# A change to a kernel

A Trainium2 kernel in raw Bass. Each change is traced through the code before it is run; then its result is given, and at the end why.

## The inputs

From the reference program:

~~~python
D_MODEL = 1024
BATCH = 1
SEQ = 512
DEPTH = 2
HEAD_DIM = 64
RET_HEADS = 8
DIL_HEADS = 8
SB_HEADS = D_MODEL // HEAD_DIM
RET_WIDTH = RET_HEADS * HEAD_DIM
DIL_WIDTH = DIL_HEADS * HEAD_DIM
SB_WIDTH = SB_HEADS * HEAD_DIM
HYB_IN = 4 * RET_WIDTH + 3 * DIL_WIDTH
D_FF = 2816
BLOCK = 128
RET_CHUNK = 128
RET_ROPE_THETA = 10000.0
ROPE_THETA = 500000.0
ROPE_DIM = HEAD_DIM // 4
DILATED_PATTERNS = ((128, 1), (512, 4), (2048, 16))
NORM_EPS = 1e-6
GN_EPS = 1e-5
N_EVEN = (DEPTH + 1) // 2
N_ODD = DEPTH // 2
MIX_WIDTH = D_MODEL
POOL_WIDTH = D_MODEL // 2
POOL_WINDOWS = (2, 4, 8, 16)
POOL_GROUPS = len(POOL_WINDOWS)
POOL_GC = POOL_WIDTH // POOL_GROUPS
NSA_HEADS = (MIX_WIDTH - POOL_WIDTH) // HEAD_DIM
KV_GROUPS = 2
HEADS_PER_GROUP = NSA_HEADS // KV_GROUPS
N_BRANCH = 3
CMP_LEN = 32
CMP_STRIDE = 16
SEL_LEN = 64
SEL_TOPN = 16
WINDOW = 512
Q_BLOCK = 128
D_FF_2 = 4 * D_MODEL
ROPE_THETA_2 = 10000.0
EPS = 1e-6
NEG = -1e30
FORCED_SCORE = 1e4
def setup_inputs(seed=0):
    out = dict(first_inputs(seed))
    for name, value in second_inputs(seed + 1).items():
        if name != "x":
            out[name + "_2"] = value
    return out
def setup_inputs(seed=0):
    import zlib
    import numpy as np
    out = dict(_drawn_inputs(seed))
    spreads = {}
    factors = {'ffn1_norm': 3.903,
     'ffn2_norm': 5.185,
     'ret_gn': 6.666,
     'final_norm': 2.67,
     'b_mod_2': 2.736,
     'norm1_2': 6.794,
     'q_norm_2': 8.0,
     'k_norm_2': 8.0}
    for name, (base, spread) in spreads.items():
        noise = np.random.default_rng([zlib.crc32(name.encode()), seed]).standard_normal(out[name].shape)
        drawn = base * np.exp(spread * noise) if base else spread * noise
        out[name] = __import__('jax').numpy.asarray(drawn.astype(out[name].dtype))
    for name, factor in factors.items():
        out[name] = (out[name] * factor).astype(out[name].dtype)
    return out
~~~

## The kernel

This version passes the check below. Parts that the changes do not touch are left out, as marked.

~~~python
from contextlib import ExitStack
import numpy as np
import concourse.bass as bass
from concourse import mybir
P = 128
SEQ = 512
D = 1024
KC = D // P
TB = SEQ // P
HD = 64
DEPTH = 2
D_FF = 2816
D_FF_2 = 4096
RET_W = 512
SLAB = 2048
# ... lines 16 to 30 left out
    at = 0
# ... lines 32 to 49 left out
        self.slab = 0
        self.proj = 0
        self.outp = 0
        self.outs = 0
# ... lines 54 to 59 left out
        self.order = range(KC)
# ... lines 61 to 75 left out
        self.sb = 0
# ... lines 77 to 81 left out
        self.oq = 0
# ... lines 83 to 105 left out
def hybrid_stack_kernel(nc, A, out, stop=None):
    def slab_cols(w, c0, c1):
        return ("cols", w, c0, c1)
    phases = []
# ... lines 110 to 116 left out
    for l in range(L):
        ffn(3 * l, wslice("ffn1_w_in", l), wslice("ffn1_w_out", l))
        phases.append(("norm", 3 * l + 1, None, None))
        if l % 2 == 0:
# ... lines 121 to 139 left out
            phases.append(("projV", w, [3072], 0))
            phases.append(("dilated", A["hyb_w_out"][0], ("projV", w, [3328], 1)))
            phases.append(("outp", A["hyb_w_out"][0], 4, 2, ("one",), "att"))
        else:
            w = A["sb_w_in"][0]
            phases.append(("projT", w, [0, 256, 1024], 8, HD ** -0.5))
            phases.append(("projV", w, [2048, 2304], 0))
# ... lines 147 to 153 stand in the diff
        phases.append(("mods", l))
        phases.append(("norm", 7 + 2 * l, (l, 0), 6 if l == 0 else None))
# ... lines 156 to 166 left out
        phases.append(("nsa", l, [1536], ("projV", w, [1536], 0), wslice("w_out_2", l), ("mod", l, 2)))
        phases.append(("outp", wslice("w_out_2", l), 4, 2, ("mod", l, 2), "att"))
        phases.append(("norm", 8 + 2 * l, (l, 3), None))
        for half in range(2):
            phases.append(("proj", "relu2", [("row", wslice("w_ff1_2", l), half * FF2_HALF * P)] * (FF2_HALF // 2)))
            phases.append(("outp", wslice("w_ff2_2", l), half * FF2_HALF, FF2_HALF // 2, ("mod", l, 5), "act"))
    if stop is not None:
# ... lines 174 to 180 stand in the diff
    with ExitStack() as ctx:
        place = [16512]
        def sb(name, shape, dt=F32, at=None):
            words = int(np.prod(shape[1:]))
            offset = place[0] if at is None else at
            t = nc.alloc_sbuf_tensor_at(name, shape, dt, offset=offset)
            if at is None:
                place[0] += (words * 4 + 31) // 32 * 32
            return t
        def sem(name):
            return ctx.enter_context(nc.semaphore(name))
        xT = sb("xT", [P, KC, SEQ])
        raw = sb("raw", [P, 2, SLAB])
        w_hi = sb("w_hi", [P, 2, SLAB], F32R)
        w_lo = sb("w_lo", [P, 2, SLAB], F32R)
        h_at = place[0]
# ... lines 197 to 202 stand in the diff
        a_lo = sb("a_lo", [P, 2, 2 * SEQ], F32R)
        stage_at = place[0]
# ... lines 205 to 207 left out
        m_in = sb("m_in", [P, 2, D])
# ... lines 209 to 222 left out
        sb_scr_lo = sb("sb_scr_lo", [P, 12 * SEQ], F32R, at=scr_at)
# ... lines 224 to 239 left out
        ps = ctx.enter_context(nc.psum_tensor("ps", [P, 8, SEQ], F32))
# ... lines 241 to 248 left out
        for name in [
            "in_loaded", "first_loaded", "first_hi", "first_lo", "zeroed", "consts_loaded", "bank_done", "bcast_done", "gate_normed", "norm_chain", "x_final", "w_hi_done",
            "w_lo_done", "slab_used", "evac_act", "evac_dve", "a_hi_done", "a_lo_done", "up_normed", "x_ready",
            "sq_done", "sums_done", "sums_copied", "ssq_done", "rms_done", "rstd_done", "h_full", "u_used", "gm_joined", "scaled", "pool_loaded", "h_hi_done", "h_lo_done", "rope_cos",
            "rope_rot", "rope_sin", "rope_done", "hn_sq", "hn_sum", "hn_ms", "hn_rms", "hn_chain", "hn_bcast",
            "hn_done", "dv_half", "ff_scaled", "bias_col", "bias_done", "dec_loaded", "ret_s", "ret_p", "ret_o", "ret_copy", "ret_mean", "ret_cen", "ret_gate",
            "ret_y", "att_s", "att_max", "att_exp", "att_t", "att_pt", "att_o", "att_rec", "att_r", "att_rc", "att_w",
# ... lines 256 to 262 stand in the diff
            s[name] = sem(name)
        w_loaded = [sem("w_loaded_even"), sem("w_loaded_odd")]
# ... lines 265 to 268 left out
        def load_slab(sp, i, e, fill):
            if not isinstance(i, int) or i >= 2:
                sp.wait_ge(s["w_lo_done"], i - 1)
            for dst, src in fill(raw[:, e % 2]):
                sp.dma_start(dst, src).then_inc(w_loaded[e % 2], 16)
        def split_hi(eng, i, e):
            eng.wait_ge(w_loaded[e % 2], i * 16 + (32 - 16 * (e % 2)))
            if not isinstance(i, int) or i >= 2:
                eng.wait_ge(s["slab_used"], i - 1)
            eng.copy(w_hi[:, e % 2], raw[:, e % 2]).then_inc(s["w_hi_done"], 1)
        def split_lo(eng, i, e):
            eng.wait_ge(s["w_hi_done"], i + 1)
            eng.tensor_tensor(w_lo[:, e % 2], raw[:, e % 2], w_hi[:, e % 2].bitcast(F32),
                              ALU.subtract).then_inc(s["w_lo_done"], 1)
        def part_hi(eng, i, part, parts):
            if part == 0:
                eng.wait_ge(w_loaded[i % 2], i * 16 + (32 - 16 * (i % 2)))
                eng.wait_ge(s["slab_used"], i - 1)
# ... lines 287 to 299 left out
        def run_steps(eng, c, n, last, step):
            full = n if not last else max(n - 2, 0)
# ... lines 302 to 304 left out
        def update_order(c):
            b = 4 + 2 * (c.proj % 2)
            return [0, b, b + 1] + [d for d in range(1, KC) if d not in (b, b + 1)]
        THREE = ((0, 0), (0, 1), (1, 0))
        def proj_piece_T(pe, e, bank, piece, inc, soon=None):
            wbuf, hbuf = (w_hi, w_lo), (h_hi, h_lo)
# ... lines 311 to 352 left out
        def pe_first_proj(pe, c):
# ... lines 354 to 358 left out
            def chunk(i, k):
                bank = 4 + 2 * (c.proj % 2)
                wbuf, hbuf = (w_hi, w_lo), (h_hi, h_lo)
# ... lines 362 to 422 left out
        def pe_proj(pe, c, n, kind):
# ... lines 424 to 429 left out
            s0, q0 = c.slab, c.proj
            def step(j, e):
                pe.wait_ge(s["w_lo_done"], j + (s0 + 1))
                if not isinstance(j, int) or q0 + j >= 2:
                    pe.wait_ge(s["evac_act"], j + (q0 - 1))
                    pe.wait_ge(s["evac_dve"], j + (q0 - 1))
                bank = 4 + 2 * ((q0 + e) % 2)
                if kind == "G":
                    wbuf, hbuf = (w_hi, w_lo), (h_hi, h_lo)
                    for k in range(KC):
                        for m, (a, b) in enumerate(THREE):
                            mm = pe.matmul(ps[0:24, bank], wbuf[a][:, (s0 + e) % 2, k * 256:k * 256 + 24], hbuf[b][:, k],
                                           start=(k == 0 and m == 0), stop=(k == KC - 1 and m == 2))
                    mm.then_inc(s["slab_used"], 1)
                    return
                if kind == "T":
                    soon, c.soon = c.soon, None
                    proj_piece_T(pe, s0 + e, bank, 0, False, soon)
                    if c.mid:
                        c.mid()
                        c.mid = None
                    proj_piece_T(pe, s0 + e, bank + 1, 1, True)
                    return
                width = 256
                wbuf, hbuf = (w_hi, w_lo), (h_hi, h_lo)
                for t in range(TB):
                    o = ps[:, bank + t // 2, (t % 2) * 256:(t % 2) * 256 + width]
                    for k in range(KC):
                        for m, (a, b) in enumerate(THREE):
                            mm = pe.matmul(o, hbuf[b][:, k, t * P:(t + 1) * P],
                                           wbuf[a][:, (s0 + e) % 2, k * 256:k * 256 + width],
                                           start=(k == 0 and m == 0), stop=(k == KC - 1 and m == 2))
                    if t == 0 and c.mid:
                        c.mid()
                        c.mid = None
                    elif t == 1 and c.soon:
                        c.soon()
                        c.soon = None
                mm.then_inc(s["slab_used"], 1)
# ... lines 469 to 479 left out
        def dense_T(pe, c, n):
            for _ in range(n):
# ... lines 482 to 485 left out
                wbuf, hbuf = (w_hi, w_lo), (h_hi, h_lo)
# ... lines 487 to 497 left out
        def pe_next_half(pe, c):
            wbuf, hbuf = (w_hi, w_lo), (h_hi, h_lo)
            for j, kind in enumerate("TTVVTT"):
                pe.wait_ge(s["w_lo_done"], c.slab + 1)
                e = c.slab % 2
                for part in range(2):
# ... lines 504 to 512 left out
                    for t in (0,) if kind == "T" else (2 * part, 2 * part + 1):
                        for k in range(KC):
                            for m, (a, b) in enumerate(THREE):
# ... lines 516 to 524 left out
                                if ticks == 48:
                                    mm.then_inc(s["slab_used" if part else "nh_mm"], 1)
# ... lines 527 to 529 left out
        def advance(fill, n):
            for _ in range(n):
                next(fill, None)
        def pe_out_half(pe, c, banks=(2, 3)):
            nb = len(banks)
            wbuf, hbuf = (w_hi, w_lo), (h_hi, h_lo)
            for d in range(KC):
                if d % 4 == 0:
                    pe.wait_ge(s["w_lo_done"], c.slab + 1)
                if d == 0:
                    pe.wait_ge(s["oq_lo"], 4 * (c.oq // KC + 1))
                if d >= nb:
                    pe.wait_ge(s["oq_x"], c.oq - nb + 1)
                for k in range(4):
                    at = k * SEQ + (d % 4) * P
                    for m, (a, b) in enumerate(THREE):
                        mm = pe.matmul(ps[:, banks[d % nb]], wbuf[a][:, c.slab % 2, at:at + P], hbuf[b][:, 4 + k],
                                       start=(k == 0 and m == 0), stop=(k == 3 and m == 2))
                        if k == 3 and m == 2:
                            mm.then_inc(s["slab_used" if d % 4 == 3 else "oq_mm"], 1)
# ... lines 550 to 555 stand in the diff
            for n, (ks, pair) in enumerate(((range(4, KC), 0), (range(4, KC), 1), (range(4), 0), (range(4), 1))):
                for k in ks:
                    for t in (2 * pair, 2 * pair + 1):
                        for m, (a, b) in enumerate(THREE):
# ... lines 560 to 566 left out
                            elif k == ks[-1] and t % 2 == 1 and m == 2 and n == 3:
                                mm.then_inc(s["slab_used"], 1)
                                c.slab += 1
                                c.proj += 1
                            yield
        POOL_UNITS = (0, 1, 3, 4)
# ... lines 573 to 578 stand in the diff
            def products(e, half, d, first, final):
                for m, (a, b) in enumerate(THREE):
                    at = half * D + d * P
                    mm = pe.matmul(ps[:, d], wbuf[a][:, (s0 + e) % 2, at:at + P],
                                   abuf[b][:, (r0 + e) % 2, half * SEQ:(half + 1) * SEQ],
                                   start=(first and m == 0), stop=(final and m == 2))
                return mm
# ... lines 586 to 591 stand in the diff
            if after == "att":
                last_banks = (4, 5)
# ... lines 594 to 603 stand in the diff
            pe.wait_ge(s["evac_dve"], c.proj - 1)
            for d in range(KC):
                if d not in last_banks:
                    products(0, 0, d, True, False)
            pe.wait_ge(s["evac_act"], c.proj)
            pe.wait_ge(s["evac_dve"], c.proj)
# ... lines 610 to 618 stand in the diff
                mm = products(0, 1, d, False, False)
            mm.then_inc(s["slab_used"], 1)
            def step(j, e):
                begin(j)
                for half in range(2):
                    for d in range(KC):
                        mm = products(e, half, d, False, False)
                mm.then_inc(s["slab_used"], 1)
            first_then_pairs(pe, 1, n - 1, step)
            begin(n - 1)
            for d in update_order(c):
                products(n - 1, 0, d, False, False)
                mm = products(n - 1, 1, d, False, True)
                mm.then_inc(s["slab_used" if d == update_order(c)[-1] else "bank_done"], 1)
# ... lines 633 to 636 left out
        def beside_proj(eng, c, n, last, step_work, split, a_split=None):
            s0, q0 = c.slab, c.proj
            def step(j, e, more, after=False):
                now = (lambda: split(eng, j + (s0 + 2), s0 + e)) if more else None
                step_work(j, e, 4 + 2 * ((q0 + e) % 2), None if after else now)
                if after and more:
                    now()
# ... lines 644 to 658 left out
        def a_split_hi(eng, c, j, e, ahead=0):
            if not isinstance(j, int) or j >= 2:
                eng.wait_ge(s["slab_used"], j + (c.slab - 1))
            src = a_chunks(c, j)
# ... lines 663 to 668 stand in the diff
            r = (c.outp + e) % 2
            eng.tensor_tensor(a_lo[:, r].rearrange("p (a t) -> p a t", a=2), src,
                              a_hi[:, r].bitcast(F32).rearrange("p (a t) -> p a t", a=2),
                              ALU.subtract).then_inc(s["a_lo_done"], 1)
        def beside_outp(eng, c, n, last, split, a_split, begun):
            s0 = c.slab
            if begun == "mix":
                a_split(eng, c, 0, 0)
                a_split(eng, c, 1, 1)
            elif begun == "att":
                eng.wait_ge(s["att_y"], c.yt)
# ... lines 680 to 686 stand in the diff
                if ahead:
                    a_split(eng, c, j + 2, e)
                if more:
                    split(eng, j + (s0 + 2), s0 + e)
# ... lines 691 to 697 stand in the diff
        def pe_rope(pe, c, xs, rot):
            for i, (x, o) in enumerate(xs):
# ... lines 700 to 704 left out
        def dve_rope(eng, c, xs, cos, sin, tmp):
            for i, (x, o) in enumerate(xs):
# ... lines 707 to 716 left out
                eng.tensor_tensor(x, xc, xs_, ALU.add).then_inc(s["rope_done"], 1)
# ... lines 718 to 732 left out
        def dve_hn_factor(eng, c, m, w, col, upto=None, eps=EPS):
# ... lines 734 to 931 left out
        def link(eng, ins, also=None):
# ... lines 933 to 939 left out
        def _(sp):
# ... lines 941 to 956 left out
            def load(n, fill):
                s0 = c.slab
                lo = min(max(0, 2 - s0), n)
                for j in range(lo):
                    if s0 + j > 0:
                        load_slab(sp, s0 + j, s0 + j, lambda dst: fill(dst, j))
                    if s0 + j == 1:
                        sp.dma_start(consts[:, :], A["consts"]).then_inc(s["consts_loaded"], 16)
                first_then_pairs(sp, lo, n, lambda j, e: load_slab(sp, j + s0, s0 + e, lambda dst: fill(dst, j)))
                c.slab += n
            decays_asked = False
            for pi, ph in enumerate(phases):
# ... lines 969 to 993 left out
                elif ph[0] in ("nsa", "dilated") or ph[:2] == ("stick", 1):
                    if ph[0] in ("nsa", "dilated"):
# ... lines 996 to 1000 left out
                        load(1, fill)
                    w_out = {"nsa": lambda: ph[4], "dilated": lambda: ph[1], "stick": lambda: ph[2]}[ph[0]]()
                    for col in (0, SEQ):
                        def fill(dst, j):
                            d3 = dst.rearrange("p (k n) -> p k n", n=SEQ)
# ... lines 1006 to 1011 stand in the diff
                        return [(d3[:, a * 4:a * 4 + 4, 0:24], rows(ph[1])[:, a * 4:a * 4 + 4, 1792:1816])
                                for a in range(2)]
                    load(1, fill)
                elif ph[0] == "rope" and not decays_asked:
                    decays_asked = True
                    sp.wait_ge(s["x_ready"], KC * sum(q[0] == "outp" for q in phases[:pi]))
                    sp.dma_start(scr[:, 0:8], A["decays"].rearrange("h p t -> p h t")).then_inc(s["dec_loaded"], 16)
                elif ph[0] == "nsa_pre" and ph[2] == 0:
                    l = ph[1]
                    before = phases[:pi]
                    sp.wait_ge(s["x_ready"], KC * sum(q[0] == "outp" for q in before))
                    for g in range(2):
                        rows_g = slice(g * HD, g * HD + HD)
                        sp.dma_start(scr[rows_g, 4:12].rearrange("p a t -> p (a t)").rearrange("p (b l o) -> p b l o", b=2, l=CMP_LEN),
                                     A["cmp_w1_2"][l].rearrange("b (l d) o -> d b l o", d=HD)).then_inc(s["cm_w"], 16)
                        sp.dma_start(w2[rows_g], A["cmp_w2_2"][l].rearrange("b d o -> d b o")).then_inc(s["cm_w"], 16)
                elif ph[0] == "nsa_pre" and ph[2] == 1:
                    sp.wait_ge(s["scaled"], 2 * (ph[1] + 1))
                    sp.dma_start(pool_w, A["pool_w_2"][ph[1]].rearrange("g c d -> c g d")).then_inc(s["pool_loaded"], 16)
            sp.wait_ge(s["x_ready"], KC * sum(ph[0] == "outp" for ph in phases))
            sp.dma_start(out, xT[:, :, :]).then_inc(s["stored"], 16)
# ... lines 1033 to 1074 left out
        SB_W = 2 * SEQ + 2 * P
# ... lines 1076 to 1085 left out
        def sb_lo(u, o):
            pair, J = sb_unit(u)
            if u >= 16 and pair % 2:
                home = (h_hi, h_lo)[o][:, :, :].rearrange("p a t -> p (a t)")
                at = sb_at[J]
# ... lines 1091 to 1096 stand in the diff
            return nbuf[:, o, 0:W] if u % 2 == 0 else act[:, 20 + o, 0:W]
        def sb_bank(u, o):
# ... lines 1099 to 1108 left out
        def nh_ticks(step, after_b):
            return 32 + 13 * step + (13 if after_b else 7)
        def nh_ended(step):
# ... lines 1112 to 1118 stand in the diff
                "p (l n) -> p l n", n=N_CMP)
        def evac_projection(ph, i, bank, mine):
# ... lines 1121 to 1134 left out
        def beside_projection(eng, c, ph, last, split, mine, name, next_ph=None, only=None):
            for i in range(len(ph[2])) if only is None else [only]:
                eng.wait_ge(s["slab_used"], c.slab + 1)
# ... lines 1138 to 1153 left out
                elif c.first_scaled and mine == 1:
                    eng.wait_ge(s["rstd_done"], c.rstds)
                    for piece in range(2):
                        dst, src = evac_projection(ph, i, bank, piece)
# ... lines 1158 to 1161 left out
                elif c.first_scaled:
                    l = c.rewrites - 1
                    eng.wait_ge(s["bias_col"], 32)
                    for piece in range(2):
                        dst, _ = evac_projection(ph, i, bank, piece)
# ... lines 1167 to 1170 left out
                elif not c.deferred:
                    dst, src = evac_projection(ph, i, bank, mine)
                    (eng.copy if mine == 0 else eng.tensor_copy)(dst, src).then_inc(s[name], 1)
                elif ph[0] in ("projT", "retention") and mine == 1:
                    eng.wait_ge(s["rstd_done"], c.rstds)
                    for piece in range(2):
                        dst, src = evac_projection(ph, i, bank, piece)
# ... lines 1178 to 1180 left out
                elif ph[0] == "projV" and mine == 0:
                    eng.wait_ge(s["rstd_done"], c.rstds)
                    for b in range(TB):
                        dst, src = evac_projection(ph, i, bank, b // 2)
# ... lines 1185 to 1206 left out
        def _(pe):
# ... lines 1208 to 1212 left out
            for ph in phases:
# ... lines 1214 to 1309 left out
                elif ph[0] == "stick":
# ... lines 1311 to 1313 left out
                    if half == 0:
                        pe.wait_ge(s["evac_act"], c.proj - 2)
                        pe.wait_ge(s["evac_dve"], c.proj - 2)
# ... lines 1317 to 1323 stand in the diff
                        pair, J = sb_unit(v)
                        if half == 0 and v >= 2:
                            pe.wait_ge(s["sb_exp"], 2 * (u - 1))
                        elif half and v < 2:
                            pe.wait_ge(s["sb_exp"], 2 * (u - 1))
                        elif half and v == 2:
                            pe.wait_ge(s["sb_y"], 4)
                        elif half:
                            pe.wait_ge(s["sb_exp"], 2 * (u - 2))
                        if half and v % 4 == 0:
                            pe.wait_ge(s["nh_t"], (6, 6, 7, 8)[pair])
# ... lines 1335 to 1360 left out
                    def sb_o(v):
# ... lines 1362 to 1364 left out
                        if J == 3 and half == 0 and pair >= 2:
                            pe.wait_ge(s["sb_y"], pair - 1)
                        elif J == 3 and half:
                            pe.wait_ge(s["nh_t"], 7)
                            pe.wait_ge(s["sb_y"], pair)
# ... lines 1370 to 1376 left out
                    for v in range(17):
# ... lines 1378 to 1381 left out
                        if v < 16:
                            if half == 0:
                                if v == 0:
                                    wait_projections(pe, c)
# ... lines 1386 to 1400 stand in the diff
                elif ph[0] == "nsa":
                    l = ph[1]
# ... lines 1403 to 1413 left out
                    pe.wait_ge(s["cb_w"], l + 1)
                    for g in range(2):
# ... lines 1416 to 1418 left out
                        tr.then_inc(s["cb_t"], 1)
                    wait_projections(pe, c)
                    for g in range(2):
                        pe.wait_ge(s["cb_pt"], 2 * l + g + 1)
# ... lines 1423 to 1508 left out
        def _(eng):
# ... lines 1510 to 1516 left out
            for pi, ph in enumerate(phases):
                last = pi == last_slabs
# ... lines 1519 to 1570 left out
                elif ph[0] == "proj":
# ... lines 1572 to 1594 left out
                    if c.proj == 0:
                        eng.activation(c_act[:, :], PR("c", 0, KC), ACT.Silu).then_inc(s["mod_silu"], 1)
                    c.relus = c.proj - c.swiglus
                    beside_proj(eng, c, n, last, work, split_hi, a_split_hi)
                    if ph[1] == "swiglu":
                        c.swiglus += n
                    else:
                        c.ffs += n
# ... lines 1603 to 1609 stand in the diff
                    if c.pending_split and phases[pi + 1:] and phases[pi + 1][0] == "proj":
                        c.pending_split()
                        c.pending_split = None
                elif ph[0] in ("projT", "projV", "projG"):
                    beside_projection(eng, c, ph, last, split_hi, 0, "evac_act", phases[pi + 1][0])
# ... lines 1615 to 1631 left out
                elif ph[0] == "dilated":
# ... lines 1633 to 1637 left out
                    def hook(i):
                        if i == 2:
                            take_late(c)
                        elif 3 <= i < 7:
# ... lines 1642 to 1645 left out
                            if i == 6:
                                eng.wait_ge(s["slab_used"], c.slab)
                                for b in range(TB):
                                    dst, src = evac_projection(ph[2], 0, 2, b // 2)
# ... lines 1650 to 1657 left out
                elif ph[0] == "stick":
                    half = ph[1]
                    u0, s0 = 16 * half, c.slab
# ... lines 1661 to 1701 left out
                    for v in range(16):
# ... lines 1703 to 1706 left out
                        if half == 0:
                            for p in nh_ended(v):
                                if 4 <= p < 8:
                                    if p == 4:
                                        eng.wait_ge(s["bias_done"], 2)
                                    if p % 2:
                                        eng.wait_ge(s["slab_used"], s0 + p // 2 + 1)
                                    else:
                                        eng.wait_ge(s["nh_mm"], p // 2 + 1)
# ... lines 1716 to 1719 left out
                                    ins.then_inc(s["nh_v"], 1)
                                if p % 2:
                                    split_hi(eng, s0 + p // 2 + 2, s0 + p // 2)
                        else:
                            if v == 1:
                                eng.wait_ge(s["slab_used"], s0)
                                split_hi(eng, s0 + 1, s0 + 1)
# ... lines 1727 to 1743 stand in the diff
                    wait_projections(eng, c)
                    eng.preload_act_table_set("exp_and_others")
                    for half in range(2):
                        eng.wait_ge(s["cb_sub"], 2 * l + half + 1)
                        p = p_cmp[:, 2 * half:2 * half + 2, :, 0:N_CMP]
                        eng.activation(p, p, ACT.Exp, scale=HD ** -0.5).then_inc(s["cb_exp"], 1)
                    beside_projection(eng, c, ph[3], last, None, 0, "evac_act")
                    for g in range(2):
                        eng.wait_ge(s["cb_t"], 2 * l + g + 1)
                        eng.copy(scr[:, 4 + g], ps[:, 2 + g]).then_inc(s["cb_pt"], 1)
                    for j in range(2):
                        eng.wait_ge(s["cb_mix"], 4 * l + 3 + j)
                        eng.copy(act[:, 6 + j], ps[:, 6 + j]).then_inc(s["cb_y"], 1)
                    c.base = 4
                    def hook(i):
                        if i in POOL_UNITS:
                            g = POOL_UNITS.index(i)
                            eng.wait_ge(s["pl_mm"], 4 * l + g + 1)
                            eng.mul(h_hi[:, 4 + g], ps[:, 2 + g % 2], PR("pool_scale", 4 * l + g)).then_inc(s["oq_hi"], 1)
# ... lines 1763 to 1807 left out
        def _(eng):
# ... lines 1809 to 1811 left out
            def accumulate(g, src, col, width=D, rows_of=1):
                def load_rows(k):
                    dst = m_in[:, k % 2, 0:width]
                    if rows_of > 1:
                        dst = dst.rearrange("p (l c) -> p l c", l=rows_of)
# ... lines 1817 to 1835 left out
                        eng.tensor_tensor(acc, acc, rows_in, ALU.add).then_inc(s["mod_add"], 1)
# ... lines 1837 to 1922 left out
        def _(eng):
# ... lines 1924 to 1938 left out
            for pi, ph in enumerate(phases):
                last = pi == last_slabs
                if ph[0] == "norm":
# ... lines 1942 to 1950 left out
                    def low(i, k):
# ... lines 1952 to 1993 left out
                    if not c.deferred:
# ... lines 1995 to 2000 left out
                        def full(i):
# ... lines 2002 to 2006 left out
                        def low(i):
# ... lines 2008 to 2028 left out
                elif ph[0] == "proj":
                    def work(j, e, bank, split):
# ... lines 2031 to 2033 left out
                        if ph[1] == "swiglu":
# ... lines 2035 to 2041 left out
                            dst = act[:, bass.ds(j, 1), :].rearrange("p a t -> p (a t)")
                            eng.tensor_tensor(dst, st[:, 0:SEQ], st[:, SEQ:], ALU.mult).then_inc(s["evac_dve"], 1)
                        else:
                            eng.wait_ge(s["slab_used"], j + (c.slab + 1))
# ... lines 2046 to 2050 left out
                            dst = act[:, bass.ds(j * 2, 2), :]
                            st = st.rearrange("p (a t) -> p a t", a=2)
                            eng.tensor_tensor(dst, st, st, ALU.mult).then_inc(s["evac_dve"], 1)
# ... lines 2054 to 2059 left out
                    beside_proj(eng, c, n, last, work, split_lo, a_split_lo)
                    if ph[1] == "swiglu":
                        c.swiglus += n
# ... lines 2063 to 2069 stand in the diff
                    def update(i, ph=ph, order=c.order, base=base, slabs=c.slab):
                        d = order[i]
                        if ph[4][0] in ("half", "one"):
# ... lines 2073 to 2076 left out
                        if i < KC - 1:
                            eng.wait_ge(s["bank_done"], base + i + 1)
                        else:
                            eng.wait_ge(s["slab_used"], slabs)
                        eng.scalar_tensor_tensor(xT[:, d], ps[:, d], g, xT[:, d], ALU.mult, ALU.add
                                                 ).then_inc(s["x_ready"], 1)
# ... lines 2083 to 2170 left out
                elif ph[0] == "stick":
                    half = ph[1]
                    u0, s0 = 16 * half, c.slab
# ... lines 2174 to 2217 left out
                    def sb_y(pair):
                        eng.wait_ge(s["sb_o"], 4 * (pair + 1))
                        eng.tensor_copy(act[:, y_at + pair % 4], ps[:, sb_obank(pair)]).then_inc(s["sb_y"], 1)
                    def next_half_T(p):
                        if p % 2:
                            eng.wait_ge(s["slab_used"], (s0 - 6 if half else s0) + p // 2 + 1)
                        else:
                            eng.wait_ge(s["nh_mm"], p // 2 + 1)
                        at = q_at + p if p < 4 else k_at + p - 8
                        eng.scalar_tensor_tensor(act[:, at], ps[:, 6 + p % 2], HD ** -0.5 if p < 4 else 1.0, rstd[:, :],
                                                 ALU.mult, ALU.mult).then_inc(s["nh_t"], 1)
                    def out_part(d):
                        if d % 4 == 3:
                            eng.wait_ge(s["slab_used"], s0 + d // 4 + 1)
                        else:
# ... lines 2233 to 2238 stand in the diff
                    for v in range(17):
# ... lines 2240 to 2251 stand in the diff
                        if v < 16 and half == 0:
                            for p in nh_ended(v):
                                if p < 4 or p >= 8:
                                    next_half_T(p)
                                if p % 2:
                                    split_lo(eng, s0 + p // 2 + 2, s0 + p // 2)
                        elif v < 16:
                            if v == 1:
                                split_lo(eng, s0 + 1, s0 + 1)
                            if v in (2, 3):
                                for g in (2 * v - 4, 2 * v - 3):
                                    eng.wait_ge(s["oq_hi"], 4 * (c.oq // KC) + g + 1)
# ... lines 2264 to 2282 stand in the diff
                    wait_projections(eng, c)
                    mx, den = cm_s[:, 0], cm_s[:, 1]
# ... lines 2285 to 2296 left out
                    for half in range(2):
                        h2 = slice(2 * half, 2 * half + 2)
                        eng.tensor_tensor(pc[:, h2], pc[:, h2], blocks(mx)[:, h2].unsqueeze(3).to_broadcast([P, 2, 8, N_CMP]),
                                          ALU.subtract).then_inc(s["cb_sub"], 1)
                    eng.wait_ge(s["cb_exp"], 2 * (l + 1))
# ... lines 2302 to 2313 left out
                        eng.tensor_copy(act[:, 4 + j], ps[:, 4 + j]).then_inc(s["cb_o"], 1)
# ... lines 2315 to 2386 left out
        at, width = CONST_COLS[name]
# ... lines 2388 to 2471 left out
def kernel(**inputs):
# ... lines 2473 to 2476 left out
    A = {n: nc.dram_tensor(f"in_{n}", a.shape, mybir.dt.from_np(a.dtype), kind="ExternalInput").ap()
# ... lines 2478 to 2482 left out
~~~

## The check

Each version is built for the chip and then run in the instruction-level simulator with its race detector on. The run must end, and the outputs must be finite and agree with the reference within bounds. A version can fail by a data race, a semaphore race, a deadlock, NaN or inf, wrong values, a read of memory that it has not written, or a refusal by the build. The simulator fills memory that was never written with NaN and refuses most reads of bytes that still belong to an earlier tile.

## Change 1, to the kernel above

~~~diff
--- before.py
+++ after.py
@@ -147,7 +147,7 @@
             phases.append(("projT", w, [1280], 14, None))
             phases.append(("stick", 0, w, [512, 768, 2560, 2816, 1536, 1792]))
             phases.append(("stick", 1, A["sb_w_out"][0]))
-            phases.append(("outp", A["sb_w_out"][0], 4, 2, ("one",), "stick"))
+            phases.append(("outp", A["sb_w_out"][0], 6, 1, ("one",), "stick"))
         ffn(3 * l + 2, wslice("ffn2_w_in", l), wslice("ffn2_w_out", l))
     for l in range(L):
         w = wslice("w_in_2", l)
@@ -174,7 +174,7 @@
         phases = phases[:stop]
     def slabs_of(ph):
         return {"proj": lambda: len(ph[2]), "outp": lambda: ph[3], "projT": lambda: len(ph[2]),
-                "projV": lambda: len(ph[2]), "projG": lambda: 1, "nsa": lambda: 3, "dilated": lambda: 3, "stick": lambda: 6 if ph[1] == 0 else 2,
+                "projV": lambda: len(ph[2]), "projG": lambda: 1, "nsa": lambda: 3, "dilated": lambda: 3, "stick": lambda: 6 if ph[1] == 0 else 3,
                 "retention": lambda: len(ph[2])}.get(ph[0], lambda: 0)()
     N_SLABS = sum(slabs_of(ph) for ph in phases)
     last_slabs = max(i for i, ph in enumerate(phases) if slabs_of(ph))
@@ -197,6 +197,7 @@
         h_hi = sb("h_hi", [P, KC, SEQ], F32R)
         h_lo_at = place[0]
         h_lo = sb("h_lo", [P, KC, SEQ], F32R)
+        om_y = sb("om_y", [P, 4, SEQ], F32R, at=place[0])
         act = sb("act", [P, FF_CHUNKS, SEQ])
         scr_at = place[0]
         a_hi = sb("a_hi", [P, 2, 2 * SEQ], F32R)
@@ -256,7 +257,7 @@
             "att_y", "sb_z", "sb_abs", "sb_e", "sb_ln", "sb_sp", "sb_msk", "sb_high", "sb_low", "sb_sum",
             "sb_cut", "sb_a", "sb_exp", "sb_o", "sb_y", "pl_sum", "pl_tail", "pl_x", "pl_mm", "gate_t",
             "gate_sig", "cm_w", "cm_kp", "cm_h", "cm_act", "cm_o", "cm_k", "kd_copy", "cb_s", "cb_sm",
-            "cb_sub", "cb_exp", "cb_t", "cb_pt", "cb_mix", "cb_o", "cb_w", "cb_y", "nh_mm", "nh_t", "nh_v", "oq_hi", "oq_lo", "oq_mm", "oq_x", "mod_silu", "mod_mul", "mod_add", "mod_red",
+            "cb_sub", "cb_exp", "cb_t", "cb_pt", "cb_mix", "cb_o", "cb_w", "cb_y", "nh_mm", "nh_t", "nh_v", "oq_hi", "oq_lo", "oq_mm", "oq_x", "om_hi", "om_lo", "om_mm", "om_x", "y6_hi", "y6_lo", "mod_silu", "mod_mul", "mod_add", "mod_red",
             "mod_row", "mod_col", "mod_bias", "gmod_one", "gmod_done", "stored", "dve_chain", "act_chain",
             "v_bd",
         ]:
@@ -550,6 +551,23 @@
                             c.slab += d % 4 == 3
                             c.oq += 1
                         yield
+        def pe_out_more(pe, c):
+            pe.wait_ge(s["w_lo_done"], c.slab + 1)
+            pe.wait_ge(s["om_lo"], 2)
+            pe.wait_ge(s["oq_x"], c.oq)
+            wbuf = (w_hi, w_lo)
+            for d in range(KC):
+                if d:
+                    pe.wait_ge(s["om_x"], d)
+                for k in range(2):
+                    at = k * D + d * P
+                    for m, (a, b) in enumerate(THREE):
+                        mm = pe.matmul(ps[:, 7], wbuf[a][:, c.slab % 2, at:at + P], om_part(k, b),
+                                       start=(k == 0 and m == 0), stop=(k == 1 and m == 2))
+                        if k == 1 and m == 2:
+                            mm.then_inc(s["slab_used" if d == KC - 1 else "om_mm"], 1)
+                            c.slab += d == KC - 1
+                        yield
         def pe_dil_values(pe, c):
             pe.wait_ge(s["w_lo_done"], c.slab + 1)
             wbuf, hbuf = (w_hi, w_lo), (h_hi, h_lo)
@@ -573,6 +591,26 @@
         def half_unit(spec, d):
             lo, per = spec["fill"]
             return lo + (12 * d + 11) // per
+        def pe_outp_stick(pe, c, products):
+            pe.wait_ge(s["w_lo_done"], c.slab + 1)
+            pe.wait_ge(s["y6_lo"], 1)
+            pe.wait_ge(s["x_ready"], KC * c.outs)
+            pe.wait_ge(s["sb_exp"], 2 * c.sb - 2)
+            pe.wait_ge(s["om_x"], KC)
+            for d in (2, 3, 4, 5, 7):
+                products(0, 0, d, True, False)
+            pe.wait_ge(s["sb_exp"], 2 * c.sb)
+            pe.wait_ge(s["sb_y"], 8)
+            for d in (0, 1, 6):
+                products(0, 0, d, True, False)
+            pe.wait_ge(s["a_lo_done"], c.outp + 1)
+            c.order = update_order(c)
+            for d in c.order:
+                mm = products(0, 1, d, False, True)
+                mm.then_inc(s["slab_used" if d == c.order[-1] else "bank_done"], 1)
+            c.slab += 1
+            c.outp += 1
+            c.outs += 1
         def pe_outp(pe, c, n, after="act"):
             s0, r0 = c.slab, c.outp
             wbuf, abuf = (w_hi, w_lo), (a_hi, a_lo)
@@ -586,6 +624,9 @@
             def begin(j):
                 pe.wait_ge(s["w_lo_done"], j + (s0 + 1))
                 pe.wait_ge(s["a_lo_done"], j + (r0 + 1))
+            if after == "stick":
+                pe_outp_stick(pe, c, products)
+                return
             begin(0)
             if c.outs:
                 pe.wait_ge(s["x_ready"], KC * c.outs)
@@ -594,10 +635,6 @@
                 pe.wait_ge(s["att_max"], 2 * c.att)
                 pe.wait_ge(s["oq_x"], c.oq)
                 pe.wait_ge(s["att_pt"], 2 * c.att)
-            elif after == "stick":
-                last_banks = (0, 1, 6)
-                pe.wait_ge(s["sb_exp"], 2 * c.sb - 2)
-                pe.wait_ge(s["oq_x"], c.oq)
             else:
                 last_banks = (4 + 2 * ((c.proj - 1) % 2), 5 + 2 * ((c.proj - 1) % 2))
             pe.wait_ge(s["evac_act"], c.proj - 1)
@@ -610,9 +647,6 @@
             if after == "att":
                 pe.wait_ge(s["att_rc"], c.attg)
                 pe.wait_ge(s["att_w"], c.attg)
-            elif after == "stick":
-                pe.wait_ge(s["sb_exp"], 2 * c.sb)
-                pe.wait_ge(s["sb_y"], 8)
             for d in last_banks:
                 products(0, 0, d, True, False)
             for d in range(KC):
@@ -663,6 +697,13 @@
             if ahead:
                 eng.wait_ge(s["evac_dve"], c.proj + 4)
             eng.copy(a_hi[:, (c.outp + e) % 2].rearrange("p (a t) -> p a t", a=2), src).then_inc(s["a_hi_done"], 1)
+        def last_y_hi(eng, c):
+            eng.copy(a_hi[:, c.outp % 2, SEQ:], act[:, 15]).then_inc(s["a_hi_done"], 1)
+        def last_y_lo(eng, c):
+            eng.wait_ge(s["a_hi_done"], c.outp + 1)
+            r = c.outp % 2
+            eng.tensor_tensor(a_lo[:, r, SEQ:], act[:, 15], a_hi[:, r, SEQ:].bitcast(F32), ALU.subtract
+                              ).then_inc(s["a_lo_done"], 1)
         def a_split_lo(eng, c, j, e, ahead=0):
             eng.wait_ge(s["a_hi_done"], j + (c.outp + 1))
             src = a_chunks(c, j)
@@ -680,7 +721,8 @@
                 a_split(eng, c, 1, 1)
             elif begun == "stick":
                 eng.wait_ge(s["sb_y"], 8)
-                a_split(eng, c, 1, 1)
+                a_split(eng, c)
+                split(eng, s0 + 1, s0 - 1)
             s0, s1 = c.slab, c.slab + n
             def step(j, e, more, ahead):
                 eng.wait_ge(s["slab_used"], j + (s0 + 1))
@@ -691,7 +733,8 @@
             full = n - 2
             first_then_pairs(eng, 0, full, lambda j, e: step(j, e, True, True))
             if not last:
-                step(full, full, True, False)
+                if n > 1:
+                    step(full, full, True, False)
                 c.pending_split = lambda: step(n - 1, n - 1, True, False)
             c.slab += n
             c.outp += n
@@ -1006,6 +1049,9 @@
                             return [(d3[:, a * 2:a * 2 + 2, :], rows(w_out)[:, a * 2:a * 2 + 2, col:col + SEQ])
                                     for a in range(2)]
                         load(1, fill)
+                    if ph[0] == "stick":
+                        load(1, lambda dst, j: [(dst[:, a * D:(a + 1) * D],
+                                                 w_out.rearrange("(k p) n -> k p n", p=P)[4 + a]) for a in range(2)])
                 elif ph[0] == "projG":
                     def fill(dst, j):
                         d3 = dst.rearrange("p (k n) -> p k n", n=256)
@@ -1091,6 +1137,8 @@
             else:
                 home, at = sb_scr_lo, (2 * (pair % 2) + o) * SB_W + sb_at[J]
             return home[:, at:at + SEQ - J * P]
+        def om_part(k, low):
+            return om_y[:, 2 * low + k]
         def sb_splits(u):
             return 2 * (u // 4 * 3 + u % 4)
         def sb_w(u, o, W):
@@ -1112,7 +1160,9 @@
             first = 0 if step == 0 else nh_ticks(step - 1, True)
             return [p for p in range(10) if first < 24 * (p + 1) <= nh_ticks(step, True)]
         def oq_ended(step, after_b):
-            return [d for d in range(KC) if divmod(3 * d + 2, 2) == (step - 4, 1 if after_b else 0)]
+            return [step - 4] if after_b and 4 <= step < 12 else []
+        def om_ended(step, after_b):
+            return [2 * (step - 12) + after_b] if 12 <= step < 16 else []
         k_compressed = k_cmp[:, 0, 0:N_CMP]
         def windows(kv):
             return scr[:, 2 * kv:2 * kv + 2].rearrange("p a t -> p (a t)")[:, 0:CMP_LEN * N_CMP].rearrange(
@@ -1317,7 +1367,7 @@
                         next_half = pe_next_half(pe, c)
                         ahead = 1
                     else:
-                        out_half = pe_out_half(pe, c, (7,))
+                        out_half, out_more = pe_out_half(pe, c, (7,)), pe_out_more(pe, c)
                         ahead = 2
                     def sb_z(v):
                         u = u0 + v
@@ -1386,15 +1436,19 @@
                                 advance(next_half, 39 if v == 0 else 7)
                             elif v == 1:
                                 advance(next_half, 12)
+                            elif v >= 12:
+                                advance(out_more, 6)
                             elif v >= 4:
-                                advance(out_half, 4)
+                                advance(out_half, 6)
                             sb_a(v)
                             if half == 0:
                                 advance(next_half, 6)
                             elif v == 0:
                                 advance(next_half, 12)
+                            elif v >= 12:
+                                advance(out_more, 6)
                             elif v >= 4:
-                                advance(out_half, 4)
+                                advance(out_half, 6)
                         if v:
                             sb_o(v - 1)
                     c.sb += 16
@@ -1603,7 +1657,7 @@
                 elif ph[0] == "outp":
                     if pi + 1 < len(phases) and phases[pi + 1][0] in ("norm", "mods"):
                         eng.preload_act_table_set("sqrt_and_others")
-                    beside_outp(eng, c, ph[3], last, split_hi, a_split_hi, ph[5])
+                    beside_outp(eng, c, ph[3], last, split_hi, last_y_hi if ph[5] == "stick" else a_split_hi, ph[5])
                     c.base = 0
                     c.order = update_order(c)
                     c.outs += 1
@@ -1727,17 +1781,20 @@
                             if v in (2, 3):
                                 for g in (2 * v - 4, 2 * v - 3):
                                     eng.copy(h_hi[:, 4 + g], act[:, g]).then_inc(s["oq_hi"], 1)
-                            for b in range(2):
-                                for d in oq_ended(v, b):
-                                    if d == 3:
-                                        split_hi(eng, s0 + 2, s0)
+                            if v == 7:
+                                split_hi(eng, s0 + 2, s0)
+                            if v == 9:
+                                eng.wait_ge(s["sb_y"], 6)
+                                for k in range(2):
+                                    eng.copy(om_part(k, 0), act[:, 12 + k]).then_inc(s["om_hi"], 1)
                             if v == 12:
-                                eng.wait_ge(s["sb_y"], 6)
-                                a_split_hi(eng, c, 0, 0)
+                                split_hi(eng, s0 + 3, s0 + 1)
+                            if v == 13:
+                                eng.wait_ge(s["sb_y"], 7)
+                                eng.copy(a_hi[:, c.outp % 2, 0:SEQ], act[:, 14]).then_inc(s["y6_hi"], 1)
                     if half:
-                        split_hi(eng, s0 + 3, s0 + 1)
                         c.oq += KC
-                    c.slab += 2 if half else 6
+                    c.slab += 3 if half else 6
                     c.sb += 16
                 elif ph[0] == "nsa":
                     l = ph[1]
@@ -2063,7 +2120,7 @@
                 elif ph[0] == "outp":
                     if ph[4][0] == "mod":
                         eng.wait_ge(s["gmod_done"], ph[4][1] + 1)
-                    beside_outp(eng, c, ph[3], last, split_lo, a_split_lo, ph[5])
+                    beside_outp(eng, c, ph[3], last, split_lo, last_y_lo if ph[5] == "stick" else a_split_lo, ph[5])
                     c.base = 0
                     c.order = update_order(c)
                     base = (KC - 1) * sum(q[0] == "outp" for q in phases[:pi])
@@ -2233,6 +2290,13 @@
                             eng.wait_ge(s["oq_mm"], c.oq // 4 * 3 + d // 4 * 3 + d % 4 + 1)
                         eng.scalar_tensor_tensor(xT[:, d], ps[:, 7], 1.0, xT[:, d], ALU.mult, ALU.add
                                                  ).then_inc(s["oq_x"], 1)
+                    def out_more(d):
+                        if d == KC - 1:
+                            eng.wait_ge(s["slab_used"], s0 + 3)
+                        else:
+                            eng.wait_ge(s["om_mm"], d + 1)
+                        eng.scalar_tensor_tensor(xT[:, d], ps[:, 7], 1.0, xT[:, d], ALU.mult, ALU.add
+                                                 ).then_inc(s["om_x"], 1)
                     for v in range(ahead):
                         sb_softplus(v)
                     c.base = 12 * half
@@ -2240,12 +2304,17 @@
                         if half:
                             if v < 2:
                                 next_half_T(10 + v)
-                            for d in oq_ended(v, 0):
-                                out_part(d)
+                            for d in om_ended(v, 0):
+                                out_more(d)
                         if v + ahead < 16:
                             sb_softplus(v + ahead)
                         if v < 16:
                             sb_cut(v)
+                            if half:
+                                for d in oq_ended(v, 1):
+                                    out_part(d)
+                                for d in om_ended(v, 1):
+                                    out_more(d)
                             sb_low(v + 1)
                         if v % 4 == 0 and v:
                             sb_y((u0 + v) // 4 - 1)
@@ -2264,19 +2333,23 @@
                                     eng.wait_ge(s["sb_y"], 4)
                                     eng.tensor_tensor(h_lo[:, 4 + g], act[:, g], h_hi[:, 4 + g].bitcast(F32), ALU.subtract
                                                       ).then_inc(s["oq_lo"], 1)
-                            for d in oq_ended(v, 1):
-                                out_part(d)
-                            for b in range(2):
-                                for d in oq_ended(v, b):
-                                    if d == 3:
-                                        split_lo(eng, s0 + 2, s0)
+                            if v == 7:
+                                split_lo(eng, s0 + 2, s0)
+                            if v == 10:
+                                for k in range(2):
+                                    eng.wait_ge(s["om_hi"], k + 1)
+                                    eng.tensor_tensor(om_part(k, 1), act[:, 12 + k], om_part(k, 0).bitcast(F32), ALU.subtract
+                                                      ).then_inc(s["om_lo"], 1)
                             if v == 13:
-                                eng.wait_ge(s["sb_y"], 6)
-                                a_split_lo(eng, c, 0, 0)
+                                split_lo(eng, s0 + 3, s0 + 1)
+                            if v == 14:
+                                eng.wait_ge(s["y6_hi"], 1)
+                                r = c.outp % 2
+                                eng.tensor_tensor(a_lo[:, r, 0:SEQ], act[:, 14], a_hi[:, r, 0:SEQ].bitcast(F32), ALU.subtract
+                                                  ).then_inc(s["y6_lo"], 1)
                     if half:
-                        split_lo(eng, s0 + 3, s0 + 1)
                         c.oq += KC
-                    c.slab += 2 if half else 6
+                    c.slab += 3 if half else 6
                     c.sb += 16
                 elif ph[0] == "nsa":
                     l = ph[1]
~~~

### Trace

1. Hunks in order.
   - The closing `outp` of the stick layer becomes chunk 6, one slab. `slabs_of` gives `stick` 1 three slabs.
   - `om_y` [P,4,SEQ] F32R is placed at `place[0]` just before `act`. Six semaphores are added.
   - `pe_out_more` is new: bank 7, chunks 4 and 5.
   - `pe_outp_stick` replaces the stick arm of `pe_outp`.
   - `last_y_hi` and `last_y_lo` fill `a_hi`/`a_lo` column half SEQ:.
   - `beside_outp` splits one slab earlier and guards `step(full, ...)`.
   - The loader adds a third slab. `oq_ended` is redefined and `om_ended` is new.
   - PE, Act and DVE get a new schedule over v = 4..15.

2. Slab content. The old total was 2 + 2 and the new one is 3 + 1, so later slab numbers and parity hold. Half 1 loads rows 0..3 at columns 0 and 512, then `w_out...[4 + a]` at `a * D`. Two DMAs of 16 give the 32 that `split_hi` expects. `pe_out_more` reads `k * D + d * P`, which matches. `outp` takes chunks 6 and 7, and `products` reads `half * D + d * P`. The y tiles are `act[:, y_at + pair % 4]`; pairs 4..7 are read as 12, 13 (om), 14 (`y6`) and 15 (last). Every chunk is counted once.

3. Does `om_y` destroy live data? It covers `act[:, 0:4]`, the first half's y. Those are read at v = 2, 3 by Act (`oq_hi`) and DVE (`oq_lo`). Act writes `om_part(k, 0)`, that is act 0 and 1, at v = 9 after `sb_y >= 6`. DVE raises the sixth at v = 8, later on its strict FIFO queue than the v = 3 reads. DVE writes act 2 and 3 at v = 10, having waited on `oq_hi` for all four Act reads. The q and k placements are in left-out lines; nothing printed puts them at 0..3 in half 1.

4. Tick counts. `pe_out_half` yields 4·3 = 12 per d, 96 in all. At v = 4..11 it advances 6 + 6, so d = v - 4 ends after `sb_a(v)`; `oq_ended(v, 1) = [v - 4]` agrees. `pe_out_more` yields 6 per d, 48 in all. At v = 12 d = 0 ends before `sb_a` and d = 1 after; at v = 15 they are 6 and 7. `om_ended` gives 2(v-12) and 2(v-12)+1, which agrees.

5. Could DVE and PE block each other? `out_part(d)` now stands between `sb_cut(v)` and `sb_low(v + 1)`. The matmul it needs follows `sb_a(v)`, whose low part, where the unit has one (J < 3), was issued by DVE at v - 1. The next d waits for `oq_x`, which DVE raises in the prior step. At v = 12 PE first waits for `w_lo_done >= s0+3` (DVE, v = 7), `om_lo >= 2` (v = 10) and `oq_x >= c.oq` (v = 11): all precede DVE's `om_ended(12, 0)`. `om_x >= 1` comes from that call, and `om_x >= 2` follows `sb_cut(12)`. No cycle appears among printed waits.

6. Splits. Act at v = 7 splits slab s0+2, needing `slab_used >= s0+1`; d = 3 supplies it at v = 7 after `sb_a`. At v = 12 it splits s0+3, needing s0+2 from d = 7 at v = 11. In `beside_outp` c.slab is s0+3, so `split(eng, s0 + 1, s0 - 1)` means slab s0+4 with equal parity, after `slab_used >= s0+3` from the last om matmul. `pending_split` then takes s0+5 after the outp slab is used. DVE follows through `w_hi_done`. The slab sequence has no gap.

7. Is the scratch under `a_hi` still live at v = 13? `sb_scr_lo` starts at the same offset. In half 1 only even pairs use it: 2·1280 = 2560 words, over `a_hi` (0..2047) and the start of `a_lo`. The last such pair is 6, v = 8..11. Act waits `sb_y >= 7`, raised after `sb_o(11)` of v = 12, behind `sb_a(11)` on PE. Pair 7 goes to h_hi/h_lo. DVE's `a_lo` write at v = 14 waits `y6_hi`, hence the same point. The region is dead by then.

8. The `outp` on PE. Chunk 6 needs `y6_lo >= 1`, which implies `y6_hi`. Banks 2, 3, 4, 5 and 7 start after `sb_exp >= 62` and `om_x >= 8`; banks 0, 1 and 6 after `sb_exp >= 64` and `sb_y >= 8`. The old `evac_*` waits are gone; projection reads precede the attention outputs that consumed them, and the `sb_y` and `sb_exp` waits lie behind those. The `oq_x` wait passed into `pe_out_more`. Each bank starts with `first` at its first product and stops on chunk 7. There are seven `bank_done` and one `slab_used`, as DVE's base of `KC - 1` per outp and `slab_used >= slabs` demand. `a_hi_done` and `a_lo_done` rise by one and `c.outp` by one everywhere.

9. `xT` is updated three times by DVE. The Trainium skill (Vector engine page) warns that same-engine read-after-write needs a semaphore. `out_more(d)` waits `om_mm`, behind PE's `oq_x >= c.oq`. The final update waits `bank_done`, behind `om_x >= KC`. `last_y_lo` reads act 15 after `sb_y >= 8`; the y6 and om lows are reached through Act's `sb_y` waits. Each hop is by semaphore.

10. With n = 1, `full = n - 2` is -1, and `first_then_pairs(eng, 0, -1, ...)` has a left-out body. An empty range is the plain reading; a parity test on a negative count would misbehave, which cannot be decided here. `step(full, ...)` itself is guarded by `n > 1`.

11. Builder limits. `om_y` takes no new space. Around 140 semaphores stay under the 256 on the core, of which some are reserved, that the Trainium skill gives in its overview. The F32R operands are written by copy and subtract like the others.

12. The riskiest new access is Act's write of `om_y` over act 0 and 1, closed by `eng.wait_ge(s["sb_y"], 6)`. The one loose point is step 10. No printed line leads to a failure, so a pass is forecast.

Verdict before the run: it passes the check (chance of passing: 80 in 100).

### Result

The version passed the check. It also gave the right result on a Trainium2 chip.

## Why change 1 passed

A near version failed with a data race:

~~~text
RaceCondition: Single-core race (core 0)
READ(sb_scr_lo_75) without proper synchronization with prior op WRITE(a_lo_57) which is DVE instruction #1034, but this READ is only synchronized with DVE instructions through #1031.
Prior Instruction I-17136 : DVE TensorTensor wait:S[y6_hi]>=1 out=[dt.float32r@a_lo_57_set+1024:[[2048, 128], [1, 512]]] in=[dt.float32@act_55_set+7168:[[11264, 128], [1, 512]], dt.float32@a_hi_56_set+1024:[[2048, 128], [1, 512]]] op=AluOpType.subtract  update:S[y6_lo]++1
[cut]
~~~

From that version to this one:

~~~diff
--- before.py
+++ after.py
@@ -198,4 +198,5 @@
         h_lo_at = place[0]
         h_lo = sb("h_lo", [P, KC, SEQ], F32R)
+        om_y = sb("om_y", [P, 4, SEQ], F32R, at=place[0])
         act = sb("act", [P, FF_CHUNKS, SEQ])
         scr_at = place[0]
@@ -722,4 +723,5 @@
                 eng.wait_ge(s["sb_y"], 8)
                 a_split(eng, c)
+                split(eng, s0 + 1, s0 - 1)
             s0, s1 = c.slab, c.slab + n
             def step(j, e, more, ahead):
@@ -1137,6 +1139,5 @@
             return home[:, at:at + SEQ - J * P]
         def om_part(k, low):
-            at = 2 * SB_W + (2 * low + k) * SEQ
-            return sb_scr_lo[:, at:at + SEQ]
+            return om_y[:, 2 * low + k]
         def sb_splits(u):
             return 2 * (u // 4 * 3 + u % 4)
@@ -1793,5 +1794,4 @@
                                 eng.copy(a_hi[:, c.outp % 2, 0:SEQ], act[:, 14]).then_inc(s["y6_hi"], 1)
                     if half:
-                        split_hi(eng, s0 + 4, s0 + 2)
                         c.oq += KC
                     c.slab += 3 if half else 6
~~~

The change most easily breaks where the `om_y` operands live. PE reads them until v = 15 in `pe_out_more`, while DVE at v = 14 already writes the chunk 6 low part into `a_lo[:, r, 0:SEQ]`.

The near version had `at = 2 * SB_W + (2 * low + k) * SEQ` in `sb_scr_lo`. With SB_W = 1280, `om_part(1, 0)` is words 3072 to 4095's first half, that is 3072..3583. `sb_scr_lo` starts at `scr_at`, `a_hi` holds 2048 words and `a_lo` starts at word 2048. The message shows the write at +1024, so r = 1 and words 3072..3583: the same bytes. The reader is likely a PE matmul of `pe_out_more`; the message names only the buffer. `y6_lo` orders only the later `outp`.

Here `om_y = sb("om_y", ..., at=place[0])` lies on act 0..3, apart from `a_lo`. Old y reads there are closed by `eng.wait_ge(s["sb_y"], 6)` before Act's copy at v = 9; before DVE's write at v = 10, Act's reads are closed by the DVE waits on `oq_hi`, and DVE's own by its waits on `om_hi`, which Act raises behind that `sb_y` wait. The deciding rule, that overlapping accesses need an ordering, is the message's; the overlap comes from the code's addresses.

The trace in hindsight. Step 3 decided it, with step 7 on the scratch. Step 9, "The final update waits `bank_done`", is false for one of eight: the last waits `eng.wait_ge(s["slab_used"], slabs)`. Likewise its "`out_more(d)` waits `om_mm`": d = 7 waits `slab_used`. Both waits are still behind the needed matmuls. Step 11's "Around 140 semaphores" recounts to 133 in the printed list with the two `w_loaded`. Steps 3, 5 and 8 rested partly on left-out lines (q and k homes, `sb_a`, bank map), and step 10 on the body of `first_then_pairs`. The pass settles these for this kernel in the simulator; the chip run gave the right result.

To carry over. When a change keeps new operands in aliased scratch while the next phase's buffers are filled early, compute the word range of each at the actual ring slot and check that the last read of one is ordered before the first write of the other.
